# A change to a kernel

A Trainium2 kernel in raw Bass. Each change is traced through the code before it is run; then its result is given, and at the end why.

## The inputs

From the reference program:

~~~python
D_MODEL = 1024
BATCH = 1
SEQ = 512
DEPTH = 2
EPS_RMS = 1e-6
EPS_LN = 1e-5
W_CONV = D_MODEL
CONV_K = 31
W_POOL = D_MODEL
POOL_WINDOWS = (2, 4, 8, 16)
POOL_GROUPS = len(POOL_WINDOWS)
POOL_GW = W_POOL // POOL_GROUPS
W_EVEN_IN = 3 * W_CONV + 2 * W_POOL
W_EVEN_MIX = W_CONV + W_POOL
LRU_HEADS = 12
LRU_HD = 128
W_LRU = LRU_HEADS * LRU_HD
LRU_CONV_K = 4
LRU_C = 8.0
N_EVEN = (DEPTH + 1) // 2
N_ODD = DEPTH // 2
N_A_LAYERS = DEPTH // 2
N_B_LAYERS = DEPTH - N_A_LAYERS
SSM_GROUP = 16
SSM_GROUPS = D_MODEL // SSM_GROUP
SSM_STATE = 64
SSM_CHUNK = 128
DT_MIN = 1e-3
DT_MAX = 1e-1
HEAD_DIM = 64
N_HEADS = D_MODEL // HEAD_DIM
N_KV_HEADS = N_HEADS // 4
GQA_GROUP = N_HEADS // N_KV_HEADS
WINDOW = 128
ATTN_BLOCK = 128
ROPE_THETA = 500000.0
ROT_DIM = HEAD_DIM // 4
D_FF = 4 * D_MODEL
PLE_DIM = 256
RMS_EPS = 1e-6
NEG_INF = -1e30
_drawn_inputs = setup_inputs
def setup_inputs(seed=0):
    out = dict(first_inputs(seed))
    for name, value in second_inputs(seed + 1).items():
        if name != "x":
            out[name + "_2"] = value
    return out
def setup_inputs(seed=0):
    import zlib
    import numpy as np
    out = dict(_drawn_inputs(seed))
    spreads = {}
    factors = {'norm_even': 4.147,
     'conv_a_b': 8.0,
     'ln_a_g': 8.0,
     'ln_a_b': 8.0,
     'pool_b': 8.0,
     'norm_odd': 6.184,
     'b_rg': 8.0,
     'b_ig': 8.0,
     'norm_mix_2': 6.611,
     'ssm_lambda_re_2': 64.0,
     'ssm_log_dt_2': 2.714,
     'ssm_b_re_2': 3.684,
     'ssm_b_im_2': 3.704,
     'ssm_c_re_2': 3.753,
     'ssm_c_im_2': 3.718,
     'kv_norm_2': 8.0,
     'attn_sinks_2': 24.665,
     'norm_ple_2': 8.0,
     'norm_final_2': 7.99}
    for name, (base, spread) in spreads.items():
        noise = np.random.default_rng([zlib.crc32(name.encode()), seed]).standard_normal(out[name].shape)
        drawn = base * np.exp(spread * noise) if base else spread * noise
        out[name] = __import__('jax').numpy.asarray(drawn.astype(out[name].dtype))
    for name, factor in factors.items():
        out[name] = (out[name] * factor).astype(out[name].dtype)
    return out
~~~

## The kernel

This version passes the check below. Parts that the changes do not touch are left out, as marked.

~~~python
import math
from contextlib import ExitStack
import numpy as np
import concourse.bass as bass
from concourse import mybir
F32 = mybir.dt.float32
F32R = mybir.dt.float32r
ALU = mybir.AluOpType
ACT = mybir.ActivationFunctionType
AX = mybir.AxisListType
T = 512
NC8 = 8
PI = math.pi
TWO_PI_HI = 6.28125
TWO_PI_MID = float(np.float32(2 * PI - 6.28125))
TWO_PI_LO = float(np.float32(2 * PI - 6.28125 - TWO_PI_MID))
ROUND = 12582912.0
VECS = [
    ("norm_even", 8), ("conv_a_w", 31 * 8), ("conv_a_b", 8), ("ln_a_g", 8), ("ln_a_b", 8),
    ("pool_b", 8), ("pool_scale", 8), ("norm_odd", 8), ("conv_c_w", 4 * 12), ("conv_c_b", 12),
    ("b_rg", 12), ("b_ig", 12), ("lru_lambda", 12), ("final_norm", 8), ("norm_mix", 16),
    ("ssm_d", 8), ("kv_norm", 8), ("norm_mlp", 16), ("norm_ple", 16), ("norm_final", 8),
    ("sinks", 16),
]
VCOL = {}
_at = 0
for _n, _c in VECS:
    VCOL[_n] = _at
    _at += _c
# ... lines 30 to 37 stand in the diff
    def stage(self, name):
        self.sem, self.n = self.k.semaphore(f"{self.name}_{name}"), 0
    def wait(self, *tokens):
        for t in tokens:
            if isinstance(t, (list, tuple)) and not (len(t) == 2 and isinstance(t[1], int)):
                self.wait(*t)
                continue
            if t is None:
                continue
            sem, value = t
            if self.seen.get(sem, 0) < value:
                self.seen[sem] = value
                self.items.append(("wait", sem, value))
    def __call__(self, fn, *tokens, quiet=False):
        self.wait(*tokens)
        if quiet:
            self.items.append(("op", fn, None, 0))
            return None
        self.n += 1
        self.items.append(("op", fn, self.sem, 1))
        return (self.sem, self.n)
    @property
    def last(self):
# ... lines 61 to 63 left out
        self.ap, self.free = ap, []
class Ring:
    def __init__(self, aps):
        self.slots = [Slot(a) for a in aps]
    def take(self):
        return self.slots.pop(0)
    def give(self, s, *tokens):
        s.free = list(tokens)
        self.slots.append(s)
# ... lines 73 to 75 left out
        self.free = []
        self.ready = {}
class Builder:
# ... lines 79 to 95 left out
    def load(self, dst, src, *tokens, sem):
        self.sp.wait(*tokens)
# ... lines 98 to 101 left out
        self.sp.items.append(("op", lambda e: e.dma_start(dst, src), sem, 16))
        return (sem, self.dma_n[sem])
    def fence(self):
        return [e.last for e in self.engines if e.last]
    def weights_init(self, raw, hi, lo, dram):
# ... lines 107 to 109 left out
        for _ in range(self.NR):
# ... lines 111 to 119 left out
    def _split(self):
# ... lines 121 to 127 left out
        self.hi_tok[i] = self.act(lambda e: e.activation(hi, raw, ACT.Copy), self.raw_tok[i], done)
        self.lo_tok[i] = self.pool(
            lambda e: e.tensor_tensor(lo, raw, hi.bitcast(F32), ALU.subtract), self.hi_tok[i], done)
        self._dma()
    def weights(self, what):
        i = len(self.used)
        self.used.append(what)
        if self.dry:
            self.order.append(what)
# ... lines 137 to 147 left out
    def mm3(self, out, wh, wl, xh, xl, start, stop, *tokens, last=False):
        self.pe.wait(*tokens)
        self.pe(lambda e: e.matmul(out, wh, xh, start=start, stop=False), quiet=True)
        self.pe(lambda e: e.matmul(out, wl, xh, start=False, stop=False), quiet=True)
        return self.pe(lambda e: e.matmul(out, wh, xl, start=False, stop=stop), quiet=not last)
    def linear(self, what, x, chunks, bank, wait_x=True):
# ... lines 154 to 156 left out
        self.pe.wait(bank.free, self.hi_tok[i], self.lo_tok[i])
        for n, c in enumerate(chunks):
            ws = slice(n * 128, n * 128 + 128)
            tok = self.mm3(bank.ap[:, :], wh[:, ws], wl[:, ws], x.hi[:, c, :], x.lo[:, c, :],
                           n == 0, n == len(chunks) - 1, x.ready[c], last=n == len(chunks) - 1)
        self.unit_done(i, tok)
        return tok
    def emit(self, block):
        def run(q, sems):
            def go(eng):
                for it in q.items:
                    if it[0] == "wait":
                        eng.wait_ge(sems[it[1]], it[2])
# ... lines 170 to 179 left out
def program(nc, ctx, k, D, stop=None):
    pe, act, dve, pool = k.pe, k.act, k.dve, k.pool
    def sb(name, shape, dt=F32, c=ctx):
        return c.enter_context(nc.sbuf_tensor(name, shape, dt))
    H = sb("H", [128, 8, T])
# ... lines 185 to 188 left out
    CO = sb("CO", [128, NCC])
# ... lines 190 to 198 left out
    BK = Ring(banks)
    TR = Ring([TMP[:, i, :] for i in range(NT)])
    ident = CO[:, 0:128]
    def vec(name, c):
        return VE[:, VCOL[name] + c:VCOL[name] + c + 1]
    k.stage("init")
    t_ve = k.load(VE[:, :], D["vecs"], sem="d_ve")
    t_h = [k.load(H[:, c, :], D["xT"][c], sem=f"d_h{c}") for c in range(8)]
# ... lines 207 to 210 left out
    H_tok = list(t_h)
    H_rd = [[] for _ in range(8)]
    pe.wait(t_ones, t_co)
    act.wait(t_ve)
    dve.wait(t_ve, t_co)
# ... lines 216 to 231 left out
    def stat_a(eps):
        b = BK.take()
        pe.wait(sumsq.tok, b.free)
# ... lines 235 to 241 left out
    def stat_b(tok):
        b = BK.take()
        pe.wait(tok, b.free)
        for j in range(4):
            t = pe(lambda e, j=j: e.matmul(b.ap[:, j * 128:j * 128 + 128], SM[:, 8 + j:9 + j].to_broadcast([128, 128]),
                                           ident, start=True, stop=True), quiet=j < 3)
# ... lines 248 to 258 left out
        dst.ready[c] = [a, d]
# ... lines 260 to 264 left out
        dst.ready[c] = [a, d]
# ... lines 266 to 268 left out
        for dst, name, off in outs:
# ... lines 270 to 272 left out
        H_tok[c] = dve(lambda e: e.tensor_tensor(H[:, c, :], H[:, c, :], src, ALU.add), toks, H_tok[c], H_rd[c])
        return H_tok[c]
    def bg(n):
        for _ in range(n):
# ... lines 277 to 296 left out
    def gate(b, t, lag, s, ts, dst, c):
        g, sg = TR.take(), TR.take()
# ... lines 299 to 306 left out
    def done(name):
        if stop != name:
            return False
        for c in range(8):
            k.load(D["out"][c], H[:, c, :], H_tok[c], sem="d_out")
        k.sp.wait(("d_out", k.dma_n["d_out"]))
        return True
    k.stage("even")
    scope = ExitStack()
# ... lines 316 to 339 left out
    for c in range(8):
# ... lines 341 to 343 left out
        def glu(rs, rt, b=bg_, t=t_g, st=st):
# ... lines 345 to 349 left out
        bv = BK.take()
        t_v = k.linear(("in_even", 0, c), P0, range(8), bv)
        def val(rs, rt, b=bv, t=t_v, st=st, c=c):
            s = st["s"]
            v = TR.take()
            d = scale_psum(v.ap[:, 0:T], b, rs, rt, t, v.free)
# ... lines 356 to 365 left out
    def windows(c, v, tv):
        g = c // 2
        w = 2 << g
        cur, tok = v, tv
# ... lines 370 to 380 left out
        d = dve(lambda e, cur=cur: e.scalar_tensor_tensor(v.ap[:, 0:T], cur.ap[:, 0:T], 1.0 / w, v.ap[:, 0:T],
                                                          ALU.mult, ALU.subtract), a, tok, tv)
        TR.give(cur, d)
        return d
    for h in range(2):
        for c in range(4 * h, 4 * h + 4):
# ... lines 387 to 389 left out
            d = scale_psum(v.ap[:, 0:T], b, lag.rs, lag.rt, t, v.free)
# ... lines 391 to 396 left out
        pe.wait(k.hi_tok[i], k.lo_tok[i])
        yb = {}
        for g in range(2):
            for n in range(2):
                b = BK.take()
                pe.wait(b.free)
                for kc in range(2):
                    o = ((g * 2 + kc) * 2 + n) * 128
                    c = (h * 2 + g) * 2 + kc
                    t = k.mm3(b.ap[:, :], wh[:, o:o + 128], wl[:, o:o + 128], P2.hi[:, c, :], P2.lo[:, c, :],
                              kc == 0, kc == 1, P2.ready[c], last=kc == 1)
                c = (h * 2 + g) * 2 + n
                s = TR.take()
                a = act(lambda e, b=b, c=c, s=s: e.activation(
                    s.ap[:, 0:T], b.ap[:, :], ACT.Identity, bias=PBS[:, c:c + 1], scale=vec("pool_scale", c)),
# ... lines 412 to 423 left out
    P2.free = [t_d]
    def out_pass(what, src, base, final, outs=(), x0=0):
        for n in range(8):
            b = BK.take()
            t = k.linear((what, base, n), src, range(x0, x0 + 8), b)
# ... lines 429 to 432 left out
        src.free = [t]
# ... lines 434 to 443 left out
    a = act(lambda e, b=b: e.activation(mu.ap[:, 0:T], b.ap[:, :], ACT.Copy, scale=1.0 / 1024), t, mu.free)
    BK.give(b, a)
    cs = []
    for c in range(8):
        d = dve(lambda e, c=c: e.tensor_tensor(CV[:, c, :], CV[:, c, :], mu.ap[:, 0:T], ALU.subtract), a, t1, cv_tok[c])
        cs.append(d)
# ... lines 450 to 453 left out
    for c in range(8):
        d = dve(lambda e, c=c: e.tensor_tensor(CV[:, c, :], CV[:, c, :], ln_rs, ALU.mult), ln_t, cs[c], sumsq.tok)
        s = TR.take()
        a = act(lambda e, c=c, s=s: e.activation(s.ap[:, 0:T], CV[:, c, :], ACT.Sigmoid, bias=vec("ln_a_b", c),
                                                 scale=vec("ln_a_g", c)), d, s.free)
        a2 = dve(lambda e, c=c: e.tensor_scalar(CV[:, c, :], CV[:, c, :], vec("ln_a_g", c), vec("ln_a_b", c),
# ... lines 460 to 462 left out
        ln.append(d)
    rs_free[ln_i] = [ln[-1]]
    for c in range(8):
        b = BK.take()
        t = k.linear(("in_even", 0, 16 + c), P0, range(8), b)
        gate(b, t, lag, Slot(CV[:, c, :]), ln[c], P2, c)
    P0.free = [t]
    lag.end([dve.last])
    P2.free = []
    out_pass("out_even", P2, 0, True, [(P0, "norm_odd", 0)])
    fence = k.fence()
    scope.close()
    if done("even"):
        return
# ... lines 477 to 485 stand in the diff
    Yh = sb("Yh", [128, 12, T], F32R, scope)
    Yl = sb("Yl", [128, 12, T], F32R, scope)
    Y = Split(Yh, Yl)
    Y.free = fence
    XP = sb("XP", [128, 3, 3 + T], F32, scope)
    GT = sb("GT", [128, 9, T], F32, scope)
    GR = Ring([GT[:, i, :] for i in range(9)])
# ... lines 493 to 498 stand in the diff
    a = act(lambda e: e.activation(SP4[:, 0, :], lam, ACT.Abs), fence)
    a = act(lambda e: e.activation(SP4[:, 0, :], SP4[:, 0, :], ACT.Exp, scale=-1.0), a)
    a = act(lambda e: e.activation(SP4[:, 0, :], SP4[:, 0, :], ACT.Ln, bias=1.0), a)
    d = dve(lambda e: e.tensor_scalar(SP4[:, 1, :], lam, -1.0, 0.0, ALU.mult, ALU.max), fence)
    d = dve(lambda e: e.tensor_tensor(SP4[:, 0, :], SP4[:, 0, :], SP4[:, 1, :], ALU.add), a, d)
    t_sp4 = dve(lambda e: e.tensor_scalar(SP4[:, 0, :], SP4[:, 0, :], 4.0, None, ALU.mult), d)
    ch = {"t": [t_sp] + fence, "m": None}
    def small(eng, fn):
        def go():
            ch["t"] = eng(fn, ch["t"])
        k.bg.append(go)
    def sw(i):
        return SW[:, i, :]
    def spc(n):
        return SPT[:, SC[n]:SC[n] + 32]
    small(act, lambda e: e.activation(sw(0), spc("ldt"), ACT.Exp))
    small(dve, lambda e: e.tensor_tensor(sw(1), spc("lre"), sw(0), ALU.mult))
    small(act, lambda e: e.activation(sw(1), sw(1), ACT.Exp))
    small(dve, lambda e: e.tensor_tensor(sw(2), spc("lim"), sw(0), ALU.mult))
    for which, quarter in ((3, 0.0), (4, 0.25)):
        small(dve, lambda e, q=quarter: e.tensor_scalar(sw(5), sw(2), 1.0 / (2 * PI), q, ALU.mult, ALU.add))
        small(dve, lambda e: e.tensor_scalar(sw(5), sw(5), ROUND, None, ALU.add))
        small(dve, lambda e: e.tensor_scalar(sw(5), sw(5), ROUND, None, ALU.subtract))
        small(dve, lambda e: e.scalar_tensor_tensor(sw(6), sw(5), -TWO_PI_HI, sw(2), ALU.mult, ALU.add))
        small(dve, lambda e: e.scalar_tensor_tensor(sw(6), sw(5), -TWO_PI_MID, sw(6), ALU.mult, ALU.add))
        small(dve, lambda e: e.scalar_tensor_tensor(sw(6), sw(5), -TWO_PI_LO, sw(6), ALU.mult, ALU.add))
        small(dve, lambda e, q=quarter: e.tensor_scalar(sw(6), sw(6), 2 * PI * q, PI, ALU.add, ALU.min))
        small(dve, lambda e: e.tensor_scalar(sw(6), sw(6), -PI, None, ALU.max))
        small(act, lambda e, w=which: e.activation(sw(w), sw(6), ACT.Sin))
    small(dve, lambda e: e.memset(PW[:, 0, 0, :], 1.0))
    small(dve, lambda e: e.memset(PW[:, 1, 0, :], 0.0))
    small(dve, lambda e: e.tensor_tensor(PW[:, 0, 1, :], sw(1), sw(4), ALU.mult))
    small(dve, lambda e: e.tensor_tensor(PW[:, 1, 1, :], sw(1), sw(3), ALU.mult))
    def small_cmul(o, x, y, t):
        for i, (p, q) in enumerate(((0, 0), (1, 1), (0, 1), (1, 0))):
# ... lines 534 to 550 stand in the diff
    small(dve, lambda e: e.tensor_tensor(sw(0), sw(0), sw(1), ALU.add))
    small(dve, lambda e: e.reciprocal(sw(0), sw(0)))
    small(dve, lambda e: e.tensor_scalar(sw(1), PW[:, 0, 1, :], 1.0, None, ALU.subtract))
    small(dve, lambda e: e.tensor_tensor(sw(2), sw(1), lre, ALU.mult))
    small(dve, lambda e: e.tensor_tensor(sw(3), PW[:, 1, 1, :], lim, ALU.mult))
    small(dve, lambda e: e.tensor_tensor(sw(4), PW[:, 1, 1, :], lre, ALU.mult))
    small(dve, lambda e: e.tensor_tensor(sw(5), sw(1), lim, ALU.mult))
    small(dve, lambda e: e.tensor_tensor(sw(2), sw(2), sw(3), ALU.add))
    small(dve, lambda e: e.tensor_tensor(sw(4), sw(4), sw(5), ALU.subtract))
    small(dve, lambda e: e.tensor_tensor(sw(2), sw(2), sw(0), ALU.mult))
    small(dve, lambda e: e.tensor_tensor(sw(4), sw(4), sw(0), ALU.mult))
    def v3(ap):
        return ap.rearrange("p (g h) -> p g h", h=16)
    def coef(i):
        return SW[:, i, :].unsqueeze(2).to_broadcast([128, 32, 16])
    br_, bi_ = (v3(SPT[:, SC[n]:SC[n] + 512]) for n in ("br", "bi"))
    def bbar():
        s = [TR.take() for _ in range(2)]
        w = ch["t"]
        for r, (x, y, op) in enumerate(((br_, bi_, ALU.subtract), (bi_, br_, ALU.add))):
            u0 = v3(s[0].ap[:, 0:512])
            u1 = v3(s[1].ap[:, 0:512])
            a = dve(lambda e, u0=u0, x=x: e.tensor_tensor(u0, coef(2), x, ALU.mult), w, s[0].free)
            b = dve(lambda e, u1=u1, y=y: e.tensor_tensor(u1, coef(4), y, ALU.mult), w, s[1].free)
            w = dve(lambda e, u0=u0, u1=u1, r=r, op=op: e.tensor_tensor(BB[:, r, :, :], u0, u1, op), a, b)
        TR.give(s[0], w)
        TR.give(s[1], w)
# ... lines 578 to 584 stand in the diff
        b = BK.take()
        t = k.linear(("in_odd", 0, h), P0, range(8), b)
        def evac(rs, rt):
            x = XR.take()
            d = scale_psum(x.ap[:, 3:], b, rs, rt, t, x.free, t_xp)
            BK.give(b, d)
            s = TR.take()
            w = [VE[:, VCOL["conv_c_w"] + 4 * h + j:VCOL["conv_c_w"] + 4 * h + j + 1] for j in range(4)]
            a = act(lambda e: e.activation(s.ap[:, 0:T], x.ap[:, 0:T], ACT.Identity, bias=vec("conv_c_b", h), scale=w[0]),
                    d, s.free)
            for j in range(1, 4):
                a = dve(lambda e, j=j: e.scalar_tensor_tensor(s.ap[:, 0:T], x.ap[:, j:j + T], w[j], s.ap[:, 0:T],
                                                             ALU.mult, ALU.add), a)
# ... lines 598 to 600 left out
    def rgig(g):
        i = k.weights(("rgig", 0, g))
        wh, wl = k.tiles(i)
        pe.wait(k.hi_tok[i], k.lo_tok[i])
        tt = []
        for h in range(4 * g, 4 * g + 4):
            o = (h % 4) * 256
            bs = []
            for r in range(2):
                b = BK.take()
                pe.wait(b.free)
                ws = slice(o + 128 * r, o + 128 * r + 128)
                bs.append((b, k.mm3(b.ap[:, :], wh[:, ws], wl[:, ws], Y.hi[:, h, :], Y.lo[:, h, :],
                                    True, True, Y.ready[h], last=True)))
# ... lines 615 to 617 left out
            a = act(lambda e, t=t, b=b0, h=h: e.activation(t.ap, b.ap[:, :], ACT.Sigmoid, bias=vec("b_rg", h)), p0, t.free)
            BK.give(b0, a)
            a2 = act(lambda e, x=ix, b=b1, h=h: e.activation(x.ap, b.ap[:, :], ACT.Sigmoid, bias=vec("b_ig", h)), p1, ix.free)
            BK.give(b1, a2)
            a = act(lambda e, t=t, h=h: e.activation(t.ap, t.ap, ACT.Tanh, scale=SP4[:, 0, h:h + 1]), a, t_sp4)
            xc, tx, ts = xcs[h]
            m = pool(lambda e, x=ix, xc=xc: e.tensor_tensor(x.ap, x.ap, xc.ap[:, 0:T], ALU.mult), a2, tx)
            TR.give(xc, m, *ts)
            tt.append((h, t, a, ix, m))
# ... lines 627 to 642 left out
    def gates(g):
        for h in range(4 * g, 4 * g + 4):
# ... lines 645 to 647 left out
            Y.free = [k.pe_tok.get(rg_unit[g])]
# ... lines 649 to 663 left out
    P0.free = [t]
    lag.end([dve.last])
    for n in range(8):
# ... lines 667 to 669 left out
        if n % 2 == 1:
            i = k.weights(("out_odd4", 0, n // 2))
            wh, wl = k.tiles(i)
            pe.wait(k.hi_tok[i], k.lo_tok[i])
            for m in range(2):
                b = BK.take()
                pe.wait(b.free)
                for kc in range(4):
                    ws = slice((4 * m + kc) * 128, (4 * m + kc) * 128 + 128)
                    t = k.mm3(b.ap[:, :], wh[:, ws], wl[:, ws], Y.hi[:, 8 + kc, :], Y.lo[:, 8 + kc, :],
                              kc == 0, kc == 3, Y.ready[8 + kc], last=kc == 3)
                c = n - 1 + m
                BK.give(b, add_to_h(c, b.ap[:, :], t))
                H_rd[c] = [sumsq(H[:, c, :], c, H_tok[c], c == 0)]
            k.unit_done(i, t)
    fence = k.fence()
    scope.close()
    if done("odd"):
        psc.close()
# ... lines 689 to 700 stand in the diff
    for c in range(8):
        H_tok[c] = dve(lambda e, c=c, rs=rs: e.scalar_tensor_tensor(H[:, c, :], H[:, c, :], vec("final_norm", c), rs,
                                                            ALU.mult, ALU.mult), rt, H_tok[c], H_rd[c])
        H_rd[c] = [sumsq(H[:, c, :], c, H_tok[c], c == 0)]
    rs_free[ri] = [H_tok[7]]
    if done("fnorm"):
        sub.close()
        scope.close()
        psc.close()
        return
    px_free = [[], []]
    mt_free = [[], []]
    px_tok = {}
# ... lines 714 to 880 stand in the diff
        TR.give(y, a)
        TR.give(g1, *split(G, q, g1.ap[:, 0:T], a))
    fence = k.fence()
    sub.close()
    scope.close()
    psc.close()
    if done("ssmx"):
        return
    scope = ExitStack()
    P1 = Split(sb("P1hb", [128, 8, T], F32R, scope), sb("P1lb", [128, 8, T], F32R, scope))
    P2 = Split(sb("P2hb", [128, 8, T], F32R, scope), sb("P2lb", [128, 8, T], F32R, scope))
    P1.free = P2.free = fence
# ... lines 893 to 904 left out
    P0.free = [t]
    if done("mix0"):
        scope.close()
        return
    def mlp(l, src, ha, hb, dst):
        bufs = [ha, hb]
        lag = Lag()
        def up(qt):
            dstq = bufs[qt % 2]
            for c in range(8):
                b = BK.take()
                t = k.linear((f"up{l}", 0, 8 * qt + c), src, range(8), b)
                def evac(rs, rt, b=b, t=t, c=c):
                    s = TR.take()
                    d = dve(lambda e: e.scalar_tensor_tensor(s.ap[:, 0:T], b.ap[:, :], 0.0, rs, ALU.max, ALU.mult),
                            t, rt, s.free)
                    BK.give(b, d)
                    a = act(lambda e: e.activation(dstq.hi[:, c, :], s.ap[:, 0:T], ACT.Square), d, dstq.free)
                    a2 = act(lambda e: e.activation(s.ap[:, 0:T], s.ap[:, 0:T], ACT.Square), a)
                    x = dve(lambda e: e.tensor_tensor(dstq.lo[:, c, :], s.ap[:, 0:T], dstq.hi[:, c, :].bitcast(F32),
                                                      ALU.subtract), a2, dstq.free)
# ... lines 926 to 929 left out
        def down(qt):
            x = bufs[qt % 2]
            for n in range(8):
# ... lines 933 to 935 left out
                if qt == 3:
                    norm_in(n, [(dst, "norm_ple", 8 * l)])
# ... lines 938 to 943 left out
        src.free = [up(3)]
        lag.end([dve.last])
        down(2)
        down(3)
    def proj(l, PJ, PT):
# ... lines 949 to 952 left out
        toks = []
        for h in range(2):
            i = k.weights((f"proj{l}", 0, h))
            wh, wl = k.tiles(i)
            pe.wait(k.hi_tok[i], k.lo_tok[i])
            for n in range(4):
                b = BK.take()
                pe.wait(b.free)
                for kc in range(2):
                    ws = slice((n * 2 + kc) * 128, (n * 2 + kc) * 128 + 128)
                    t = k.mm3(b.ap[:, :], wh[:, ws], wl[:, ws], PT.hi[:, kc, :], PT.lo[:, kc, :],
                              kc == 0, kc == 1, PT.ready[kc], last=kc == 1)
                toks.append(act(lambda e, b=b, c=4 * h + n: e.activation(PJ[:, c, :], b.ap[:, :], ACT.Copy), t, PT.free))
                BK.give(b, toks[-1])
            k.unit_done(i, t)
        return toks
    def ple(l, src, PJ, tp, outs):
        lag = Lag()
        for n in range(8):
            b = BK.take()
            t = k.linear((f"gate{l}", 0, n), src, range(8), b)
            def evac(rs, rt, b=b, t=t, n=n):
                s = TR.take()
                d = scale_psum(s.ap[:, 0:T], b, rs, rt, t, s.free)
# ... lines 977 to 982 left out
        src.free = [t]
        lag.end([dve.last])
    PJ = sb("PJ", [128, 8, T], F32, scope)
    PT = Split(sb("PTh", [128, 2, T], F32R, scope), sb("PTl", [128, 2, T], F32R, scope))
    PT.free = fence
    tp = proj(0, PJ, PT)
    mlp(0, P1, P0, P2, P1)
    if done("mlp0"):
        scope.close()
        return
    ple(0, P1, PJ, tp, [(P0, "norm_mix", 8), (P2, "kv_norm", 0)])
    if done("ple0"):
        scope.close()
        return
    fence = k.fence()
    scope.close()
    k.stage("att")
    scope = ExitStack()
    P1 = Split(sb("P1hc", [128, 8, T], F32R, scope), sb("P1lc", [128, 8, T], F32R, scope))
    P2b = Split(sb("P2hc", [128, 8, T], F32R, scope), sb("P2lc", [128, 8, T], F32R, scope))
    P1.free = fence
    at = ExitStack()
# ... lines 1005 to 1010 left out
    t_ro = k.load(RO[:, :, :], D["rope"], fence, sem="d_ro")
# ... lines 1012 to 1036 left out
    def ropes(keep):
        while len(pend) > keep:
            dst, s, d, key = pend.pop(0)
# ... lines 1040 to 1044 left out
    for hf in range(2):
        i = k.weights(("wv", 0, hf))
        wh, wl = k.tiles(i)
        pe.wait(k.hi_tok[i], k.lo_tok[i], [b.free for b in vb])
        for tb in range(4):
            for kc in range(4):
# ... lines 1051 to 1055 left out
                pe.wait(P2.ready[c])
                pe(lambda e, o=o, xh=xh, w=wh[:, ws], c=c: e.matmul(o, xh, w, start=c == 0, stop=False), quiet=True)
                pe(lambda e, o=o, xh=xh, w=wl[:, ws]: e.matmul(o, xh, w, start=False, stop=False), quiet=True)
                t = pe(lambda e, o=o, xl=xl, w=wh[:, ws], c=c: e.matmul(o, xl, w, start=False, stop=c == 7),
                       quiet=kc != 3)
# ... lines 1061 to 1070 left out
    P0.free = [t]
# ... lines 1072 to 1075 left out
    def scores(n):
        blk, kv = n // 4, n % 4
        k0, nk = (128, 128) if blk == 0 else (0, 256)
        p_ = slice(64 * (kv % 2), 64 * (kv % 2) + 64)
# ... lines 1080 to 1082 left out
        for hp in range(2):
            b = BK.take()
            pe.wait(b.free, rope_tok["k", kv // 2])
# ... lines 1086 to 1091 left out
            bv = b.ap[:, :].rearrange("p (a k) -> p a k", a=2)[:, :, 0:nk]
# ... lines 1093 to 1115 left out
    def attend(n, out, w):
# ... lines 1117 to 1119 left out
        for hf in halves:
            b = BK.take()
            pe.wait(b.free)
# ... lines 1123 to 1130 left out
        for s, _ in out:
            TR.give(s, t)
        b = BK.take()
        pe.wait(b.free)
        p_ = slice(64 * (kv % 2), 64 * (kv % 2) + 64)
# ... lines 1136 to 1139 left out
        for s, _, _ in wt:
            TR.give(s, t)
        cs = slice(4 * (kv // 2), 4 * (kv // 2) + 4)
        ts = slice(128 * blk, 128 * blk + 128)
        bv = b.ap[p_, :].rearrange("p (c t) -> p c t", c=4)
# ... lines 1145 to 1159 left out
    acc_free[0] = [dve.last, act.last]
    fence = k.fence()
    at.close()
    PJ = sb("PJb", [128, 8, T], F32, scope)
    PT = Split(sb("PThb", [128, 2, T], F32R, scope), sb("PTlb", [128, 2, T], F32R, scope))
    PT.free = fence
    P2b.free = fence
# ... lines 1167 to 1171 left out
    P1.free = [t]
    if done("mix1"):
        scope.close()
# ... lines 1175 to 1177 left out
    if done("mlp1"):
        scope.close()
        return
    ple(1, P0, PJ, tp, [])
    rs, rt, ri = stat_b(stat_a(1e-6))
    for c in range(8):
        s = TR.take()
        d = dve(lambda e, c=c, s=s, rs=rs: e.scalar_tensor_tensor(s.ap[:, 0:T], H[:, c, :], vec("norm_final", c), rs,
                                                          ALU.mult, ALU.mult), rt, H_tok[c], s.free)
        o = k.load(D["out"][c], s.ap[:, 0:T], d, sem="d_out")
    k.sp.wait(o)
    scope.close()
def matrices(x):
    heads = [(0, 4), (1, 5), (2, 6), (3, 7), (8, 12), (9, 13), (10, 14), (11, 15)]
    cols = np.concatenate([np.arange(64) + 64 * h for pair in heads for h in pair])
    rg = np.concatenate([x["w_rg"][0], x["w_ig"][0]])
# ... lines 1194 to 1214 left out
def pack(order, mats):
    out = np.empty((len(order), 128, 8, 128), np.float32)
    for i, what in enumerate(order):
# ... lines 1218 to 1228 left out
        else:
            for j, (r, c) in enumerate(unit_tiles(what)):
                out[i, :, j, :] = m[r * 128:r * 128 + 128, c * 128:c * 128 + 128]
    return out.reshape(len(order), 128, 1024)
def vectors(x):
    cols = []
    def add(v, n):
        cols.append(np.asarray(v).reshape(n, 128).T)
    add(x["norm_even"][0], 8)
    cols.append(x["conv_a_w"][0].reshape(31, 8, 128).transpose(2, 1, 0).reshape(128, 248))
    for n in ("conv_a_b", "ln_a_g", "ln_a_b", "pool_b", "pool_scale", "norm_odd"):
        add(x[n][0], 8)
    cols.append(x["conv_c_w"][0].reshape(4, 12, 128).transpose(2, 1, 0).reshape(128, 48))
# ... lines 1242 to 1245 left out
    add(x["ssm_d_2"][0], 8)
# ... lines 1247 to 1250 left out
    cols.append(np.repeat(x["attn_sinks_2"][0][None, :], 128, axis=0))
    return np.ascontiguousarray(np.concatenate(cols, axis=1))
def constants():
    c = np.zeros((128, NCC), np.float32)
    c[:, 0:128] = np.eye(128, dtype=np.float32)
# ... lines 1256 to 1259 left out
    i = np.arange(128)[:, None]
    j = np.arange(256)[None, :]
    ok = (j <= i + 128) & (i + 128 - j < 128)
    c[:, CC["mask"]:CC["mask"] + 256] = np.where(ok, 0.0, -1e30)
    for g in range(4):
        w = 2 << g
        c[:, CC["cnt"] + 16 * g:CC["cnt"] + 16 * g + 16] = w / np.minimum(np.arange(1, 17), w)
    return c
def rope_tables():
    inv = np.float32(500000.0) ** (-np.arange(0, 16, 2, dtype=np.float32) / np.float32(16))
    ang = np.arange(T, dtype=np.float32)[None, :] * inv[:, None].astype(np.float32)
    r = np.zeros((128, 2, T), np.float32)
    r[:, 0, :] = 1.0
    for base in (0, 8, 64, 72):
        r[base:base + 8, 0, :] = np.cos(ang)
        r[base:base + 8, 1, :] = np.sin(ang)
    return r
def ssm_parameters(x):
    def gn(a):
        return a.reshape(32, 2, 64).transpose(1, 2, 0).reshape(128, 32)
    ldt = np.repeat(x["ssm_log_dt_2"][0][:, None], 64, axis=1)
# ... lines 1281 to 1287 stand in the diff
    with ExitStack() as ctx:
        k = Builder(nc, ctx, order)
        program(nc, ctx, k, D, stop)
        if order is not None:
            with nc.Block() as block:
                k.emit(block)
    return k.used
def layout(x, order):
    t = lambda a: np.ascontiguousarray(a)
    return {
        "w": pack(order, matrices(x)),
        "xT": t(x["x"][0].T.reshape(8, 128, T)),
        "pT": t(x["p_2"][:, 0].transpose(0, 2, 1).reshape(2, 2, 128, T).transpose(0, 2, 1, 3)),
# ... lines 1301 to 1305 left out
SHAPES = {"w": (1, 128, 1024), "xT": (8, 128, T), "pT": (2, 128, 2, T), "vecs": (128, NV), "consts": (128, NCC),
          "rope": (128, 2, T), "ssm": (128, NSC)}
def kernel(**inputs):
# ... lines 1309 to 1311 left out
    x = {n: np.asarray(a) for n, a in inputs.items()}
# ... lines 1313 to 1316 left out
    out = r.results[0]["out_0"].reshape(1024, T)
    return np.ascontiguousarray(out.T).reshape(1, T, 1024)
~~~

## The check

Each version is built for the chip and then run in the instruction-level simulator with its race detector on. The run must end, and the outputs must be finite and agree with the reference within bounds. A version can fail by a data race, a semaphore race, a deadlock, NaN or inf, wrong values, a read of memory that it has not written, or a refusal by the build. The simulator fills memory that was never written with NaN and refuses most reads of bytes that still belong to an earlier tile.

## Change 1, to the kernel above

~~~diff
--- before.py
+++ after.py
@@ -30,8 +30,8 @@
 NV = _at
 CC = {"ident": 0, "rot": 128, "mask": 256, "cnt": 512, "sgn": 576}
 NCC = 580
-SC = {"lre": 0, "lim": 32, "ldt": 64, "br": 96, "bi": 608, "cr": 1120, "ci": 1632}
-NSC = 2144
+SC = {"lre": 0, "lim": 32, "ldt": 64, "br": 96, "bi": 608, "cr": 1120, "ci": 1632, "d4": 2144}
+NSC = 2176
 class Engine:
     def __init__(self, k, name):
         self.k, self.name, self.items, self.seen, self.sem, self.n = k, name, [], {}, None, 0
@@ -477,9 +477,9 @@
     k.stage("odd")
     psc = ExitStack()
     SPT = sb("SPT", [128, NSC], F32, psc)
-    PW = sb("PW", [128, 2, 9, 32], F32, psc)
+    PW = sb("PW", [128, 2, 5, 32], F32, psc)
     BB = sb("BB", [128, 2, 32, 16], F32, psc)
-    A8 = sb("A8", [128, 2, 2, 32], F32, psc)
+    A4 = sb("A4", [128, 2, 2, 32], F32, psc)
     SW = sb("SW", [128, 12, 32], F32, psc)
     SP4 = sb("SP4", [128, 2, 12], F32, psc)
     scope = ExitStack()
@@ -493,6 +493,7 @@
     XR = Ring([XP[:, i, :] for i in range(3)])
     for s in GR.slots + XR.slots:
         s.free = fence
+    D4 = SPT[:, SC["d4"]:SC["d4"] + 32]
     t_xp = pool(lambda e: e.memset(XP[:, :, 0:3], 0.0), fence)
     t_sp = k.load(SPT[:, :], D["ssm"], fence, sem="d_sp")
     lam = VE[:, VCOL["lru_lambda"]:VCOL["lru_lambda"] + 12]
@@ -534,17 +535,10 @@
             small(dve, lambda e, i=i, p=p, q=q: e.tensor_tensor(t[i], x[p], y[q], ALU.mult))
         small(dve, lambda e: e.tensor_tensor(o[0], t[0], t[1], ALU.subtract))
         small(dve, lambda e: e.tensor_tensor(o[1], t[2], t[3], ALU.add))
-    tmp4 = SW[:, 0:12, :]
-    for n in (1, 2, 4):
-        x = [PW[:, r, 1:1 + n, :] for r in range(2)]
-        y = [PW[:, r, n:n + 1, :].to_broadcast([128, n, 32]) for r in range(2)]
-        o = [PW[:, r, n + 1:2 * n + 1, :] for r in range(2)]
-        if n < 4:
-            t4 = [SW[:, 4 + 2 * i:4 + 2 * i + n, :] for i in range(4)]
-        else:
-            t4 = [BB[:, 0, 4 * 2 * i:4 * 2 * i + 8, :].rearrange("p a b -> p (a b)").rearrange("p (m g) -> p m g", m=4)
-                  for i in range(4)]
-        small_cmul(o, x, y, t4)
+    for n in (1, 2):
+        small_cmul([PW[:, r, n + 1:2 * n + 1, :] for r in range(2)], [PW[:, r, 1:1 + n, :] for r in range(2)],
+                   [PW[:, r, n:n + 1, :].to_broadcast([128, n, 32]) for r in range(2)],
+                   [SW[:, 4 + 2 * i:4 + 2 * i + n, :] for i in range(4)])
     lre, lim = spc("lre"), spc("lim")
     small(dve, lambda e: e.tensor_tensor(sw(0), lre, lre, ALU.mult))
     small(dve, lambda e: e.tensor_tensor(sw(1), lim, lim, ALU.mult))
@@ -578,7 +572,7 @@
         ch["t"] = w
     k.bg.append(bbar)
     for i, (r, sg) in enumerate(((0, 1.0), (0, 1.0), (1, -1.0), (1, 1.0))):
-        small(dve, lambda e, i=i, r=r, sg=sg: e.tensor_scalar(A8[:, i // 2, i % 2, :], PW[:, r, 8, :], sg, None, ALU.mult))
+        small(dve, lambda e, i=i, r=r, sg=sg: e.tensor_scalar(A4[:, i // 2, i % 2, :], PW[:, r, 4, :], sg, None, ALU.mult))
     lag = Lag()
     xcs, heads = {}, {}
     def xr_unit(h):
@@ -689,12 +683,13 @@
         return
     k.stage("ssm")
     scope = ExitStack()
-    U = sb("U", [128, 8, T], F32, scope)
-    SS = sb("SS", [128, 65, 2, 32], F32, scope)
+    U4 = sb("U4", [128, 32, 128], F32, scope)
+    SS = sb("SS", [128, 129, 2, 32], F32, scope)
     BX = sb("BX", [128, 2, 32, 32], F32, scope)
     sub = ExitStack()
-    PX = sb("PX", [128, 2, 2, 8, 128], F32, sub)
-    MT = sb("MT", [128, 2, 2, 8, 128], F32, sub)
+    U = sb("U", [128, 2, T], F32, sub)
+    PX = sb("PX", [128, 2, 2, 4, 128], F32, sub)
+    MT = sb("MT", [128, 2, 2, 4, 128], F32, sub)
     t_px = pool(lambda e: e.memset(PX[:, :, :, :, :], 0.0), fence)
     t_ss = pool(lambda e: e.memset(SS[:, 0, :, :], 0.0), fence)
     rs, rt, ri = stat_b(stat_a(1e-6))
@@ -714,167 +709,180 @@
     def in_tables(q):
         z = q % 2
         t = [TR.take() for _ in range(4)]
-        tv = [s.ap[:, 0:512].rearrange("p (j g h) -> p j g h", j=8, g=4) for s in t]
+        tv = [s.ap[:, 0:256].rearrange("p (g j h) -> p g j h", g=4, j=4) for s in t]
         def pw(r):
-            return PW[:, r, 7::-1, 4 * q:4 * q + 4].unsqueeze(3).to_broadcast([128, 8, 4, 16])
+            return PW[:, r, 3::-1, 4 * q:4 * q + 4].rearrange("p m g -> p g m").unsqueeze(3).to_broadcast([128, 4, 4, 16])
         def b_(r):
-            return BB[:, r, 4 * q:4 * q + 4, :].unsqueeze(1).to_broadcast([128, 8, 4, 16])
+            return BB[:, r, 4 * q:4 * q + 4, :].unsqueeze(2).to_broadcast([128, 4, 4, 16])
         tk = []
         for i, (x, y) in enumerate(((0, 0), (1, 1), (0, 1), (1, 0))):
-            eng = pool if i % 2 else dve
-            tk.append(eng(lambda e, i=i, x=x, y=y: e.tensor_tensor(tv[i], pw(x), b_(y), ALU.mult), t[i].free, ch["t"]))
+            tk.append(pool(lambda e, i=i, x=x, y=y: e.tensor_tensor(tv[i], pw(x), b_(y), ALU.mult), t[i].free, ch["t"]))
         out = []
         for r, op in ((0, ALU.subtract), (1, ALU.add)):
             for par in range(2):
                 ps = slice(64 * par, 64 * par + 64)
-                o = PX[ps, z, r, :, :].rearrange("p j (g w h) -> p j g w h", g=4, w=2)[:, :, :, par, :]
+                o = PX[ps, z, r, :, :].rearrange("p g (j w h) -> p g j w h", j=4, w=2)[:, :, :, par, :]
                 out.append(dve(lambda e, r=r, op=op, ps=ps, o=o: e.tensor_tensor(o, tv[2 * r][ps], tv[2 * r + 1][ps], op),
                                tk[2 * r], tk[2 * r + 1], px_free[z], t_px))
         for s in t:
             TR.give(s, out[-1])
-        px_tok[q] = [out[1], out[3]]
+        px_tok[q] = out
     def transposes(q):
         z = q % 2
         toks = []
-        last = None
         for r in range(2):
-            for hf in range(2):
-                b = BK.take()
-                pe.wait(b.free, px_tok[q])
-                for j in range(4):
-                    last = pe(lambda e, b=b, r=r, j=j, hf=hf: e.transpose(
-                        b.ap[:, j * 128:j * 128 + 128], PX[:, z, r, 4 * hf + j, :], ident), quiet=j < 3)
-                a = act(lambda e, b=b, r=r, hf=hf: e.activation(
-                    MT[:, z, r, 4 * hf:4 * hf + 4, :].rearrange("p a b -> p (a b)"), b.ap[:, :], ACT.Copy), last, mt_free[z])
-                BK.give(b, a)
-                toks.append(a)
-        a = act(lambda e: e.activation(BX[:, :, 4 * q:4 * q + 4, :].rearrange("p r g h -> p r (g h)"),
-                                       PX[:, z, :, 7, :], ACT.Copy), px_tok[q])
-        px_free[z] = [last, a]
+            b = BK.take()
+            pe.wait(b.free, px_tok[q])
+            for g in range(4):
+                last = pe(lambda e, b=b, r=r, g=g: e.transpose(b.ap[:, g * 128:g * 128 + 128], PX[:, z, r, g, :], ident),
+                          quiet=g < 3)
+            a = act(lambda e, b=b, r=r: e.activation(MT[:, z, r, :, :].rearrange("p a b -> p (a b)"), b.ap[:, :],
+                                                     ACT.Copy), last, mt_free[z])
+            BK.give(b, a)
+            toks.append(a)
+        a = [pool(lambda e, r=r: e.tensor_copy(BX[:, r, 4 * q:4 * q + 4, :], PX[:, z, r, :, 96:128]), px_tok[q], fence)
+             for r in range(2)]
+        px_free[z] = [last, *a]
         return toks, a
     in_tables(0)
+    in_tables(1)
     rs, rt, ri = stat_b(stat_a(1e-6))
-    in_tables(1)
     u_tok = []
+    u4_tok = {}
     for c in range(8):
-        u_tok.append(dve(lambda e, c=c, rs=rs: e.scalar_tensor_tensor(U[:, c, :], H[:, c, :], vec("norm_mix", c), rs,
-                                                              ALU.mult, ALU.mult), rt, H_tok[c]))
+        u_tok.append(dve(lambda e, c=c, rs=rs: e.scalar_tensor_tensor(
+            U[:, c % 2, :], H[:, c, :], vec("norm_mix", c), rs, ALU.mult, ALU.mult),
+            rt, H_tok[c], u4_tok.get(c - 2), fence))
         H_rd[c] = H_rd[c] + [u_tok[c]]
+        if c % 2 == 1:
+            ts = []
+            for j in range(4):
+                for pr in range(4):
+                    src = U[32 * pr:32 * pr + 32, :, j::4]
+                    dst = U4[32 * j:32 * j + 32, 4 * (c - 1) + pr:4 * (c + 1):4, :]
+                    if (4 * j + pr) % 3 == 2:
+                        ts.append(act(lambda e, d=dst, s=src: e.activation(d, s, ACT.Copy), u_tok[c - 1:c + 1], fence))
+                    else:
+                        ts.append(dve(lambda e, d=dst, s=src: e.tensor_copy(d, s), u_tok[c - 1:c + 1], fence))
+            u4_tok[c - 1] = u4_tok[c] = ts
     rs_free[ri] = [u_tok[7]]
+    bx_tok = []
     v_tok = []
-    bx_tok = []
-    SSv = SS[:, :, :, :].rearrange("p c r x -> p r c x")
     for q in range(8):
         z = q % 2
         mt, a = transposes(q)
         bx_tok.append(a)
-        for pr in range(4):
+        for hp in range(2):
             b = BK.take()
-            pe.wait(b.free, mt, u_tok[q])
-            p_ = slice(32 * pr, 32 * pr + 32)
-            for r in range(2):
-                for j in range(8):
-                    t = pe(lambda e, b=b, r=r, j=j, p_=p_: e.matmul(
-                        b.ap[:, 64 * r:64 * r + 64], MT[p_, z, r, j, :], U[p_, q, j::8], start=j == 0, stop=j == 7),
-                        quiet=not (r == 1 and j == 7)) if False else pe(
-                        (lambda b, r, j, p_, z, q: lambda e: e.matmul(
-                            b.ap[:, 64 * r:64 * r + 64], MT[p_, z, r, j, :], U[p_, q, j::8], start=j == 0, stop=j == 7))(b, r, j, p_, z, q),
-                        quiet=not (r == 1 and j == 7))
-            a = act((lambda b, x: lambda e: e.activation(SSv[:, :, 1:65, x], b.ap[:, 0:128].rearrange("p (r c) -> p r c", r=2),
-                                                        ACT.Copy))(b, 4 * q + pr), t, fence)
+            pe.wait(b.free, mt, u4_tok[q])
+            for x in range(2):
+                g = 2 * hp + x
+                for r in range(2):
+                    t = pe(lambda e, b=b, r=r, x=x, g=g, z=z, q=q: e.matmul(
+                        b.ap[:, 256 * x + 128 * r:256 * x + 128 * r + 128], MT[:, z, r, g, :], U4[:, 4 * q + g, :],
+                        start=True, stop=True), quiet=not (x == 1 and r == 1))
+            o = SS[:, 1:129, :, 4 * q + 2 * hp:4 * q + 2 * hp + 2].rearrange("p c r x -> p x r c")
+            a = act(lambda e, b=b, o=o: e.activation(o, b.ap[:, :].rearrange("p (x r c) -> p x r c", x=2, r=2), ACT.Copy),
+                    t, fence)
             BK.give(b, a)
         v_tok.append(a)
         mt_free[z] = [t]
         if q + 2 < 8:
             in_tables(q + 2)
+    fence2 = [pe.last, act.last, dve.last, pool.last]
+    sub.close()
+    sub = ExitStack()
+    CA = sb("CA", [128, 2, 2, 4, 5, 32], F32, sub)
+    TT = sb("TT", [128, 2, 4, 128], F32, sub)
+    t_ca = pool(lambda e: e.memset(CA[:, :, :, :, :, :], 0.0), fence2)
+    t_tt = pool(lambda e: e.memset(TT[:, :, :, :], 0.0), fence2)
+    cr_, ci_ = (v3(SPT[:, SC[n]:SC[n] + 512]) for n in ("cr", "ci"))
+    ca_free = [[], []]
+    ca_tok, tt_tok = {}, {}
+    def out_tables(q):
+        z = q % 2
+        t = [TR.take() for _ in range(4)]
+        tv = [s.ap[:, 0:320].rearrange("p (g m h) -> p g m h", g=4, m=5) for s in t]
+        def pw(r):
+            return PW[:, r, :, 4 * q:4 * q + 4].rearrange("p m g -> p g m").unsqueeze(3).to_broadcast([128, 4, 5, 16])
+        def c_(x):
+            return x[:, 4 * q:4 * q + 4, :].unsqueeze(2).to_broadcast([128, 4, 5, 16])
+        tk = []
+        for i, (x, y) in enumerate(((cr_, 0), (ci_, 1), (cr_, 1), (ci_, 0))):
+            tk.append(pool(lambda e, o=tv[i], x=c_(x), y=pw(y): e.tensor_tensor(o, x, y, ALU.mult), t[i].free, ch["t"]))
+        n = dve(lambda e, x=t[2].ap[:, 0:320]: e.tensor_scalar(x, x, -1.0, None, ALU.mult), tk[2])
+        out = []
+        for r in range(2):
+            for par in range(2):
+                ps = slice(64 * par, 64 * par + 64)
+                out.append(dve(lambda e, ps=ps, o=CA[ps, z, r, :, :, 16 * par:16 * par + 16], x=tv[2 * r], y=tv[2 * r + 1]:
+                               e.tensor_tensor(o, x[ps], y[ps], ALU.subtract), tk, n, ca_free[z], t_ca))
+        for s in t:
+            TR.give(s, out[-1])
+        ca_tok[q] = out
+    def toeplitz(q):
+        z = q % 2
+        b = BK.take()
+        pe.wait(b.free, ca_tok[q], bx_tok)
+        for g in range(4):
+            for r in range(2):
+                t = pe(lambda e, b=b, g=g, r=r: e.matmul(
+                    b.ap[0:32, 128 * g:128 * g + 128], BX[:, r, 4 * q + g, :],
+                    CA[:, z, r, g, 0:4, :].rearrange("p m h -> p (m h)"), start=r == 0, stop=r == 1),
+                    quiet=not (g == 3 and r == 1))
+        bv = b.ap[0:32, :].rearrange("p (g n) -> p g n", g=4)
+        ts = [act(lambda e, j=j: e.activation(TT[32 * j:32 * j + 32, z, :, 32 * j:128], bv[:, :, 0:128 - 32 * j],
+                                              ACT.Copy), t, ca_free[z], t_tt) for j in range(4)]
+        BK.give(b, ts[-1])
+        for g in range(4):
+            d4 = D4[:, 4 * q + g:4 * q + g + 1]
+            ts.append(dve(lambda e, g=g, d4=d4: e.scalar_tensor_tensor(TT[:, z, g, :], ident, d4, TT[:, z, g, :],
+                                                                      ALU.mult, ALU.add), ts[:4]))
+        tt_tok[q] = ts[4:]
+    out_tables(0)
+    toeplitz(0)
+    out_tables(1)
+    toeplitz(1)
     tS = [v_tok[-1], t_ss]
     SC4 = TR.take()
     s1, s2 = SC4.ap[:, 0:64].rearrange("p (r x) -> p r x", r=2), SC4.ap[:, 64:128].rearrange("p (r x) -> p r x", r=2)
     w = SC4.free
-    for c in range(2, 64):
-        a = dve(lambda e, c=c: e.tensor_tensor(s1, SS[:, c - 1, :, :], A8[:, 0, :, :], ALU.mult), tS, w)
-        b = dve(lambda e, c=c: e.tensor_tensor(s2, SS[:, c - 1, ::-1, :], A8[:, 1, :, :], ALU.mult), tS, w)
+    for c in range(2, 128):
+        a = dve(lambda e, c=c: e.tensor_tensor(s1, SS[:, c - 1, :, :], A4[:, 0, :, :], ALU.mult), tS, w)
+        b = dve(lambda e, c=c: e.tensor_tensor(s2, SS[:, c - 1, ::-1, :], A4[:, 1, :, :], ALU.mult), tS, w)
         a = dve(lambda e, c=c: e.tensor_tensor(s1, s1, SS[:, c, :, :], ALU.add), a)
         tS = dve(lambda e, c=c: e.tensor_tensor(SS[:, c, :, :], s1, s2, ALU.add), a, b)
         w = tS
     TR.give(SC4, tS)
-    fence2 = [pe.last, act.last, dve.last, pool.last]
-    sub.close()
-    sub = ExitStack()
-    CA = sb("CA", [128, 2, 2, 4, 9, 32], F32, sub)
-    BD = sb("BD", [128, 2, 8, 128], F32, sub)
-    t_ca = pool(lambda e: e.memset(CA[:, :, :, :, :, :], 0.0), fence2)
-    t_bd = pool(lambda e: e.memset(BD[:, :, :, :], 0.0), fence2)
-    cr_, ci_ = (v3(SPT[:, SC[n]:SC[n] + 512]) for n in ("cr", "ci"))
-    ca_free = [[], []]
-    bd_free = [[], []]
     G = P0
     for q in range(8):
         z = q % 2
-        t = [TR.take() for _ in range(4)]
-        tv = [s.ap[:, 0:576].rearrange("p (g m h) -> p g m h", g=4, m=9) for s in t]
-        def pw(r, q=q):
-            return PW[:, r, :, 4 * q:4 * q + 4].rearrange("p m g -> p g m").unsqueeze(3).to_broadcast([128, 4, 9, 16])
-        def c_(x, q=q):
-            return x[:, 4 * q:4 * q + 4, :].unsqueeze(2).to_broadcast([128, 4, 9, 16])
-        tk = []
-        for i, (x, y) in enumerate(((cr_, 0), (ci_, 1), (cr_, 1), (ci_, 0))):
-            eng = pool if i % 2 else dve
-            tk.append(eng(lambda e, o=tv[i], x=c_(x), y=pw(y): e.tensor_tensor(o, x, y, ALU.mult), t[i].free, ch["t"]))
-        out = []
-        for par in range(2):
-            ps = slice(64 * par, 64 * par + 64)
-            o = CA[ps, z, 0, :, :, 16 * par:16 * par + 16]
-            out.append(dve(lambda e, ps=ps, o=o, x=tv[0], y=tv[1]: e.tensor_tensor(o, x[ps], y[ps], ALU.subtract),
-                           tk[0], tk[1], ca_free[z], t_ca))
-            o = CA[ps, z, 1, :, :, 16 * par:16 * par + 16]
-            n = dve(lambda e, ps=ps, x=tv[2]: e.tensor_scalar(x[ps], x[ps], -1.0, None, ALU.mult), tk[2])
-            out.append(dve(lambda e, ps=ps, o=o, x=tv[2], y=tv[3]: e.tensor_tensor(o, x[ps], y[ps], ALU.subtract),
-                           n, tk[3], ca_free[z], t_ca))
-        for s in t:
-            TR.give(s, out[-1])
         b = BK.take()
-        pe.wait(b.free, out, bx_tok)
-        for pr in range(4):
+        pe.wait(b.free, tS, tt_tok[q], u4_tok[q])
+        for g in range(4):
+            o = b.ap[:, 128 * g:128 * g + 128]
+            pe(lambda e, o=o, z=z, g=g, q=q: e.matmul(o, TT[:, z, g, :], U4[:, 4 * q + g, :], start=True, stop=False),
+               quiet=True)
             for r in range(2):
-                t_k = pe((lambda b, pr, r, z, q: lambda e: e.matmul(
-                    b.ap[32 * pr:32 * pr + 32, 0:256], BX[:, r, 4 * q + pr, :],
-                    CA[:, z, r, pr, 0:8, :].rearrange("p m h -> p (m h)"), start=r == 0, stop=r == 1))(b, pr, r, z, q),
-                    quiet=not (pr == 3 and r == 1))
-        bd = []
-        for pr in range(4):
-            p_ = slice(32 * pr, 32 * pr + 32)
-            bd.append(act((lambda b, p_, z: lambda e: e.activation(
-                BD[p_, z, :, p_], b.ap[p_, 0:256].rearrange("p (m h) -> p m h", m=8), ACT.Copy))(b, p_, z),
-                t_k, bd_free[z], t_bd))
-        BK.give(b, bd[-1])
-        b = BK.take()
-        pe.wait(b.free, u_tok[q], tS)
-        for pr in range(4):
-            pass
-        pe.wait(bd)
-        bv = b.ap[:, :].rearrange("p (i c) -> p i c", i=8)
-        uv = U[:, q, :].rearrange("p (c i) -> p i c", i=8)
-        for tau in range(8):
-            pe(lambda e, bv=bv, uv=uv, z=z, tau=tau: e.matmul(bv[:, tau:8, :], BD[:, z, tau, :], uv[:, 0:8 - tau, :],
-                                                             start=tau == 0, stop=False, skip_group_check=True), quiet=True)
-        for pr in range(4):
-            p_ = slice(32 * pr, 32 * pr + 32)
-            for i in range(8):
-                for r in range(2):
-                    t_y = pe((lambda bv, p_, i, r, pr, z, q: lambda e: e.matmul(
-                        bv[p_, i, :], CA[:, z, r, pr, 1 + i, :], SS[:, 0:64, r, 4 * q + pr], start=False,
-                        stop=r == 1 and i == 7, skip_group_check=True))(bv, p_, i, r, pr, z, q),
-                        quiet=not (pr == 3 and i == 7 and r == 1))
-        ca_free[z] = [t_y]
-        bd_free[z] = [t_y]
+                t = pe(lambda e, o=o, z=z, g=g, q=q, r=r: e.matmul(
+                    o, CA[:, z, r, g, 1:5, :].rearrange("p m h -> p (m h)"), SS[:, 0:128, r, 4 * q + g],
+                    start=False, stop=r == 1), quiet=not (g == 3 and r == 1))
+        ca_free[z] = [t]
+        if q + 2 < 8:
+            out_tables(q + 2)
+            toeplitz(q + 2)
         y, g1 = TR.take(), TR.take()
-        yv = y.ap[:, 0:T].rearrange("p (c i) -> p i c", i=8)
-        d = dve(lambda e, yv=yv, uv=uv, bv=bv, q=q: e.scalar_tensor_tensor(yv, uv, vec("ssm_d", q), bv, ALU.mult, ALU.add),
-                t_y, y.free)
-        BK.give(b, d)
-        a = act(lambda e, y=y, g=g1: e.activation(g.ap[:, 0:T], y.ap[:, 0:T], ACT.Square), d, g1.free)
-        a = dve(lambda e, g=g1: e.tensor_scalar(g.ap[:, 0:T], g.ap[:, 0:T], 0.044715, 1.0, ALU.mult, ALU.add), a)
+        yt = []
+        for i in range(4):
+            for pr in range(4):
+                o, x = y.ap[32 * pr:32 * pr + 32, i:T:4], b.ap[32 * i:32 * i + 32, 128 * pr:128 * pr + 128]
+                if i < 2:
+                    yt.append(act(lambda e, o=o, x=x: e.activation(o, x, ACT.Copy), t, y.free))
+                else:
+                    yt.append(dve(lambda e, o=o, x=x: e.tensor_copy(o, x), t, y.free))
+        BK.give(b, yt)
+        a = act(lambda e, y=y, g=g1: e.activation(g.ap[:, 0:T], y.ap[:, 0:T], ACT.Square), yt, g1.free)
+        a = dve(lambda e, y=y, g=g1: e.tensor_scalar(g.ap[:, 0:T], g.ap[:, 0:T], 0.044715, 1.0, ALU.mult, ALU.add), a)
         a = dve(lambda e, y=y, g=g1: e.tensor_tensor(g.ap[:, 0:T], g.ap[:, 0:T], y.ap[:, 0:T], ALU.mult), a)
         a = act(lambda e, g=g1: e.activation(g.ap[:, 0:T], g.ap[:, 0:T], ACT.Sigmoid, scale=2 * math.sqrt(2 / PI)), a)
         a = dve(lambda e, y=y, g=g1: e.tensor_tensor(g.ap[:, 0:T], g.ap[:, 0:T], y.ap[:, 0:T], ALU.mult), a)
@@ -1281,7 +1289,8 @@
     b = [x[n][0].reshape(32, 2, 64, 16).transpose(1, 2, 0, 3).reshape(128, 512) for n in ("ssm_b_re_2", "ssm_b_im_2")]
     c = [x[n][0].reshape(32, 2, 16, 64).transpose(1, 3, 0, 2).reshape(128, 512) for n in ("ssm_c_re_2", "ssm_c_im_2")]
     return np.ascontiguousarray(np.concatenate(
-        [gn(x["ssm_lambda_re_2"][0]), gn(x["ssm_lambda_im_2"][0]), gn(ldt)] + b + c, axis=1))
+        [gn(x["ssm_lambda_re_2"][0]), gn(x["ssm_lambda_im_2"][0]), gn(ldt)] + b + c
+        + [np.tile(x["ssm_d_2"][0].reshape(32, 32).T, (4, 1))], axis=1))
 def build(nc, order, arrays, stop=None):
     D = {n: nc.dram_tensor(f"in_{n}", a, F32, kind="ExternalInput").ap() for n, a in arrays.items()}
     D["out"] = nc.dram_tensor("out_0", (8, 128, T), F32, kind="ExternalOutput").ap()
~~~

### Trace

**Step 1. The diff by hunk.**
- Constants: `SC` gains `"d4": 2144`; `NSC` becomes 2176.
- Odd-stage buffers: `PW` 9 to 5 powers; `A8` becomes `A4`, same shape.
- `D4`: a view of `SPT[:, 2144:2176]`.
- Powers: doubling for n = 1, 2 only, scratch in `SW`.
- `A4` filled from `PW[:, r, 4, :]`.
- SSM buffers: `U4`, `SS` with 129 columns, `U` cut to two slots and moved into `sub`, `PX`/`MT` halved.
- `in_tables`, `transposes`: 4-step chunks; products on `pool`; `BX` copied by `pool`.
- New repack of `U` into `U4`; state matmuls with K = 128.
- `sub` is reopened before the scan; `CA` goes from 9 to 5 powers; `TT`, `out_tables`, `toeplitz` are new.
- Scan runs to 127; output loop uses `TT`, `CA`, `SS`; evacuation by `act` and `dve`.
- Host: `ssm` gains tiled `ssm_d_2`.

**Step 2. Host columns.** 3·32 + 2·512 + 2·512 + 32 = 2176, equal to `NSC`, and `SHAPES` uses `NSC`. `reshape(32, 32).T` puts channel 32·G + h at row h, column G; the tile repeats it for four row blocks. `D4[:, 4 * q + g]` at partition 32j + h is therefore channel 128q + 32g + h, as the identity add needs.

**Step 3. Powers.** n = 1 writes `PW[2]` from `PW[1]·PW[1]`; n = 2 writes `PW[3:5]` from `PW[1:3]·PW[2]`. Index 4 is the last of 5. Scratch for n = 2 ends at 4 + 6 + 2 = 12, the end of `SW`. Does scratch destroy `sw(4)`? `PW[:, 0, 1, :]` has consumed it earlier in the same `ch["t"]` chain. `A4` gets (re, re) and (−im, +im), matching the reversed read `::-1` in the scan.

**Step 4. Input tables.** `3::-1` gives powers 3, 2, 1, 0 for j = 0..3. `tv` has shape [128, 4, 4, 16] and `o` has [64, 4, 4, 16] per parity; three free dims each. The other parity's elements are zero from `t_px`, on which the `dve` writes wait. `pool` has SBUF operands only. Slot reuse: each slot is given back with `out[-1]`, the last reader on `dve`, a strict FIFO. `px_free[z] = [last, *a]` covers PE reads and both `pool` copies before q + 2 rewrites `PX`. `96:128` is j = 3, power 0, so `BX` holds plain B.

**Step 5. Repack.** At c = 1, the slice `4 * (c - 1) + pr:4 * (c + 1):4` is pr, 4 + pr: two entries against the two slots of `U`. At c = 3: 8 + pr, 12 + pr. At c = 7: 24 + pr, 28 + pr, at most 31. Source [32, 2, 128] equals destination [32, 2, 128], starts on multiples of 32. Is slot 0 overwritten at c = 2 while a copy reads it? `u4_tok.get(c - 2)` is the list of all 16 copies of c = 1, on both engines; c = 3 gets the same list. The list of two tokens `u_tok[c - 1:c + 1]` is not taken for one token, because its second element is a tuple, not an int.

**Step 6. State matmuls.** `MT[:, z, r, g, :]` has partitions (j, 32 channels), the layout of `U4`. Columns 256x + 128r + 128 end at 512, one bank. The evacuation view "p x r c" matches the PSUM order, and `SS[:, 1:129]` holds 128 columns. `mt_free[z] = [t]` guards `MT`; t is the last matmul of the pair z. `t` at hp = 1 is not quiet, so it covers earlier ones: matmuls complete in program order by the Trainium skill's TensorE page.

**Step 7. Reused memory.** `CA` and `TT` lie where `U`, `PX`, `MT` were. `fence2` takes the last token of all four engines after the q = 7 work; both memsets wait on it, `dve` writes wait on `t_ca`, `act` writes on `t_tt`. No DMA touches these tiles. For the first opening, `MT` writes follow PE, which follows `px_tok`, which follows `t_px`, which waited on `fence`; `U`, `U4`, `SS`, `BX` name `fence`. These close.

**Step 8. Output tables and Toeplitz.** r = 0 is Cr·Ar − Ci·Ai; r = 1 is −Cr·Ai − Ci·Ar, with `n` awaited before the subtraction. 4·5·16 = 320 columns, below the 576 formerly used in these slots. The kernel matmul writes 32 partitions × 512 columns in four groups that run one after another, so a later start clears bits of finished groups only. Block row j of `TT` gets lags 0.. from column 32j: output i = j + lag, right. Lower blocks stay zero from the memset. Each pass overwrites the diagonal blocks before `dve` adds D; it waits on `ts[:4]`, so D is not added twice. For q + 2, `act` waits on `ca_free[z]`, whose last matmul also follows the `TT` reads of q. `BX` is covered by `bx_tok`, a list of eight lists, unfolded by `wait`.

**Step 9. Scan and outputs.** `SS[1]` is the state after chunk 0, `SS[0]` zero; c = 2 to 127 updates in place, with `tS`, `w`, `a`, `b` ordering scratch. Output reads `SS[:, 0:128]`, the state before each chunk, with `CA` powers 1..4. Column 128 is written, never read. `tS` carries `t_ss` and the last `act` evacuation transitively to PE. In the bank, each g is start, add, add; no group interleaves.

**Step 10. Does the evacuation collide in PSUM?** `act` reads rows 0–63 (i = 0, 1), `dve` rows 64–127. By the Trainium skill's PSUM page, different quadrants of one bank run clean. In `y`, `act` writes times 4c, 4c + 1 and `dve` 4c + 2, 4c + 3: interleaved but disjoint elements. `BK.give(b, yt)` and the Square's wait take all 16 tokens. The partition map 32·pr + h, time 4c + i, is the true one.

**Step 11. Hang and capture.** Every wait names an instruction issued earlier in the program, so no cycle forms. `toeplitz(q + 2)` holds a second bank while `b` is open; two at once also occurs in `rgig`. Deferred lambdas bind loop values by defaults or by function scope.

**Step 12. Space.** New SSM scope: 16384 + 33024 + 8192 + 20480 = 78080 B against 73984; `psc` falls by 896 B net. Growth is 3200 B; the permanent buffers are left out, so the full total cannot be formed.

**Step 13. Weighing.** No fault was followed to a failure. Riskiest is the split evacuation of `b`, closed by the quadrant choice `if i < 2`, and next the reuse of `sub`, closed by `fence2`. What remains is unseen space and how finely the race detector separates interleaved elements. The forecast is a pass.

Verdict before the run: it passes the check (chance of passing: 79 in 100).

### Result

The version passed the check.

## Why change 1 passed

A near version failed with a data race:

~~~text
PsumBankConflict: PSUM bank conflict (core 0): DVE READ(B6) and the earlier Activation READ(B6) both use PSUM bank 6, partitions 0-31, and nothing orders them: the earlier instruction is Activation instruction #402 and engine DVE is only synchronized with Activation instructions through #400.
Prior Instruction I-9475 : ACT Activation out=[dt.float32@TMP_set+501696:[[5184, 32], [4, 128]]] in=[dt.float32@B6_set+384:[[512, 32], [1, 128]], 0, 1, 0] func=ActivationFunctionType.Copy  update:S[act_ssm]++1
Current Instruction I-13553 : DVE TensorCopy out=[dt.float32@TMP_set+4032:[[5184, 32], [4, 128]]] in=[dt.float32@B6_set:[[512, 32], [1, 128]]]  update:S[dve_ssm]++1
~~~

From that version to this one:

~~~diff
--- before.py
+++ after.py
@@ -877,5 +877,5 @@
             for pr in range(4):
                 o, x = y.ap[32 * pr:32 * pr + 32, i:T:4], b.ap[32 * i:32 * i + 32, 128 * pr:128 * pr + 128]
-                if pr % 2:
+                if i < 2:
                     yt.append(act(lambda e, o=o, x=x: e.activation(o, x, ACT.Copy), t, y.free))
                 else:
~~~

The easiest place to break is the new evacuation of `b`, where two engines empty one PSUM bank with no wait between them. `if i < 2` keeps it right: `x` starts at `b.ap[32 * i:32 * i + 32, ...]`, so i = 0, 1 send partitions 0–63 to `act` and i = 2, 3 send 64–127 to `dve`. No 32-partition quadrant is read by both.

The near version split by `if pr % 2:`. There `pr` selects only the columns of `b` (and the partitions of `y`), so both engines read every quadrant. The message shows that for i = 0: ACT I-9475 reads `B6_set+384` (pr = 3) and DVE I-13553 reads `B6_set` (pr = 0), both on partitions 0–31. The columns differ and both are reads, yet it is refused. Every copy waits only on `t, y.free`, so nothing orders the pair.

The deciding rule, in the Trainium skill's PSUM page and matched by the message, is that two engines must not access one bank and quadrant unordered, read against read included, while different quadrants of a bank run clean. That page reports wrong data and error 1004 for such a collision on trn2; the near version on a chip is not run.

Both consumers of the split are covered: `BK.give(b, yt)` and the Square's wait take all 16 tokens.

The trace in hindsight. The forecast was right. Step 10 decided it: it asked whether the evacuation collides in PSUM, set rows 0–63 for `act` against rows 64–127 for `dve`, and closed on the quadrant rule, which is exactly where the near version failed. Recounted: 2176 columns in step 2, scratch ending at 12 in step 3, PSUM columns ending at 512 in step 6, and 78080 B against 73984 with net growth of 3200 B in step 12.

Two doubts were left open. Step 12 could not total the space because permanent buffers are left out; the build accepted it. Step 13 doubted how finely the race detector separates the interleaved elements of `y`; it did not object.

To carry over. When the evacuation of one PSUM bank is shared between ScalarE and VectorE without a wait, check that the split follows the operand's 32-partition quadrants; disjoint columns do not help, and two reads count as a conflict.
